# A change to a kernel

A Trainium2 kernel in raw Bass. Each change is traced through the code before it is run; then its result is given, and at the end why.

## The inputs

From the reference program:

~~~python
D_MODEL = 1024
BATCH = 1
SEQ = 256
DEPTH = 2
FOX_HEADS = 8
FOX_HEAD_DIM = 64
FOX_WIDTH = FOX_HEADS * FOX_HEAD_DIM
MLA_HEADS = 8
MLA_NOPE_DIM = 64
MLA_ROPE_DIM = 32
MLA_V_DIM = 64
MLA_WIDTH = MLA_HEADS * MLA_V_DIM
D_MIX = FOX_WIDTH + MLA_WIDTH
Q_LORA_RANK = 256
KV_LORA_RANK = 128
ROPE_THETA = 10000.0
IN_WIDTH = 3 * FOX_WIDTH + FOX_HEADS + Q_LORA_RANK + KV_LORA_RANK + MLA_ROPE_DIM
Q_BLOCK = 128
N_GROUPS = 8
EXPERTS_PER_GROUP = 4
N_EXPERTS = N_GROUPS * EXPERTS_PER_GROUP
TOP_K_IN_GROUP = 2
D_EXPERT = 256
EXPERT_BLOCK = 128
NORM_EPS = 1e-6
MIX_WIDTH = D_MODEL // 2
RET_HEAD_DIM = 128
RET_HEADS = MIX_WIDTH // RET_HEAD_DIM
RET_CHUNK = 128
ROPE_BASE = 10000.0
RWKV_HEAD_DIM = 64
RWKV_HEADS = MIX_WIDTH // RWKV_HEAD_DIM
DECAY_LORA = 64
AAA_LORA = 64
GATE_LORA = 128
CONV_WIDTH = 3
N_BRANCHES = 3
RET_COLS = 4 * MIX_WIDTH
RWKV_COLS = 3 * MIX_WIDTH + DECAY_LORA + AAA_LORA + GATE_LORA
CONV_COLS = 3 * MIX_WIDTH
N_GROUPS_2 = 4
TOP_K = 2
def setup_inputs(seed=0):
    out = dict(first_inputs(seed))
    for name, value in second_inputs(seed + 1).items():
        if name != "x":
            out[name + "_2"] = value
    return out
def setup_inputs(seed=0):
    import zlib
    import numpy as np
    out = dict(_drawn_inputs(seed))
    spreads = {}
    factors = {'q_norm': 2.889,
     'norm1_g_2': 3.206,
     'norm2_g_2': 3.994,
     'final_norm_g_2': 8.601,
     'b_ada_2': 2.672,
     'b_gate_2': 8.0,
     'ret_gn_g_2': 8.0,
     'rwkv_k_k_2': 17.804,
     'rwkv_gn_g_2': 29.979,
     'b_router_group_2': 22.755,
     'b_router_expert_2': 7.081}
    for name, (base, spread) in spreads.items():
        noise = np.random.default_rng([zlib.crc32(name.encode()), seed]).standard_normal(out[name].shape)
        drawn = base * np.exp(spread * noise) if base else spread * noise
        out[name] = __import__('jax').numpy.asarray(drawn.astype(out[name].dtype))
    for name, factor in factors.items():
        out[name] = (out[name] * factor).astype(out[name].dtype)
    return out
~~~

## The kernel

This version passes the check below. Parts that the changes do not touch are left out, as marked.

~~~python
from contextlib import ExitStack
import numpy as np
import concourse.bass as bass
from concourse import mybir
F32 = mybir.dt.float32
I32 = mybir.dt.int32
ALU = mybir.AluOpType
ACT = mybir.ActivationFunctionType
AX = mybir.AxisListType.X
P = 128
L = 2
T = 256
TT = T // P
D = 1024
KT = D // P
# ... lines 16 to 31 left out
RING = 6
SLOT = 4096
# ... lines 34 to 52 left out
        freq = np.float32(10000.0) ** (-np.arange(half, dtype=np.float32) / np.float32(half))
        put(f"freq{half}", np.tile(freq.astype(np.float32)[None, :], (P, 1)))
    lg = np.log1p(-np.exp2(-5.0 - np.arange(RH, dtype=np.float32))).astype(np.float32)
    rel = (p[None, :] - p[:, None]).astype(np.float32)
    scale = np.float32(P ** -0.5)
    put("ret_in", np.stack([np.where(rel >= 0, np.exp(lg[h] * np.maximum(rel, 0)), 0) * scale for h in range(RH)], 1))
    put("ret_k", np.exp(lg[None, :] * (P - 1 - p[:, None])) * scale)
    put("ret_q", np.exp(lg[None, :] * (p[:, None] + 1.0)))
    same = p[:, None] // CH == p[None, :] // CH
    put("before", same & (p[:, None] < p[None, :]))
    put("upto", same & (p[:, None] <= p[None, :]))
    put("after", same & (p[:, None] > p[None, :]))
    put("chunk", p[:, None] // CH == np.arange(NCH)[None, :])
    put("iota", np.tile(np.arange(1.0, 33.0)[None, :], (P, 1)))
    put("start", np.tile((np.arange(T) % CH == 0)[None, :], (P, 1)))
    put("inner", np.tile((np.arange(T) % CH != 0)[None, :], (P, 1)))
    return np.ascontiguousarray(np.concatenate(cols, 1))
CONST_TABLE = constants()
VEC1, VEC2, VECG = {}, {}, {}
VEC1_PARTS = [("attn_norm", 8), ("q_norm", 2), ("kv_norm", 1), ("fox_out_norm", 4), ("mla_out_norm", 4), ("ffn_norm", 8)]
VEC2_PARTS = [("norm1_g_2", 8), ("norm2_g_2", 8), ("b_ada_2", 48), ("ret_gn_g_2", 4), ("rwkv_mu_2", 14), ("rwkv_w0_2", 4),
              ("rwkv_a0_2", 4), ("rwkv_k_k_2", 4), ("rwkv_k_a_2", 4), ("rwkv_r_k_2", 4), ("rwkv_gn_g_2", 4),
              ("conv_w_2", 12), ("b_gate_2", 24)]
VECG_PARTS = [("final_norm", 8), ("final_norm_g_2", 8)]
for _table, _parts in ((VEC1, VEC1_PARTS), (VEC2, VEC2_PARTS), (VECG, VECG_PARTS)):
    _at = 0
    for _name, _n in _parts:
        _table[_name] = (_at, _at + _n)
        _at += _n
N1 = sum(n for _, n in VEC1_PARTS)
N2 = sum(n for _, n in VEC2_PARTS)
NV = sum(n for _, n in VECG_PARTS)
R1_N, R2_N = NG1 + NE, NG2 + NE
# ... lines 86 to 92 stand in the diff
    with ctx:
        def sb(name, shape, dt=F32):
            return ctx.enter_context(nc.sbuf_tensor(name, shape, dt))
        owners, layer_sems = [ctx], []
        def sem(name):
            s = owners[-1].enter_context(nc.semaphore(name))
            layer_sems.append(s)
            return s
        def step(eng, s):
            count = [0]
            def run(ins):
                count[0] += 1
                ins.then_inc(s, 1)
                eng.wait_ge(s, count[0])
            return run
        ring = sb("ring", [P, RING, SLOT])
        hT = sb("hT", [P, KT, T])
        xnT = sb("xnT", [P, KT, T])
        cst = sb("cst", [P, CONST_TABLE.shape[1]])
        vec = sb("vec", [P, max(N1, N2)])
        vecg = sb("vecg", [P, NV])
        row = sb("row", [1, 64])
        small = sb("small", [P, SMALL1])
        rope_tab = sb("rope_tab", [P, 2, TT, ROPE // 2])
        ret_tab = sb("ret_tab", [P, 2, TT, P // 2])
        arena = sb("arena", [P, 17920])
        mod = sb("mod", [P, 6 * KT])
        mod_sums = sb("mod_sums", [P, L, 6 * KT])
        gains = sb("gains", [P, 2, KT])
        offs = sb("offs", [P, 112], I32)
        meta = sb("meta", [P, 2], I32)
        spare = sb("spare", [P, 2])
        pc = sb("pc", [P, MT, TT * NCH])
        bank = [ctx.enter_context(nc.psum_tensor(f"bank{i}", [P, 512], F32)) for i in range(8)]
# ... lines 127 to 138 left out
        def ar(at, *shape, n=P):
            size = int(np.prod(shape))
            v = arena[0:n, at:at + size]
            if len(shape) == 2:
                v = v.rearrange("p (a b) -> p a b", a=shape[0])
            if len(shape) == 3:
                v = v.rearrange("p (a b c) -> p a b c", a=shape[0], b=shape[1])
            return v
        sets = [dict(loaded=[sem(f"w_loaded{i}_{s}") for s in range(RING)], used=sem(f"w_used{i}"), vec_in=sem(f"vec_in{i}")) for i in range(2)]
        turn = [0]
        def w_loaded(s):
            return sets[turn[0]]["loaded"][s]
        def w_used():
            return sets[turn[0]]["used"]
        def load(sp, n, src, width=SLOT):
            if n >= RING:
                sp.wait_ge(w_used(), n - RING + 1)
            sp.dma_start(ring[:, n % RING, 0:width], src).then_inc(w_loaded(n % RING), 16)
        def load_early(sp, n, src, width=SLOT):
            sp.dma_start(ring[:, n, 0:width], src).then_inc(sets[1 - turn[0]]["loaded"][n], 16)
        def arrived(pe, n):
            pe.wait_ge(w_loaded(n % RING), 16 * (n // RING + 1))
        def chunk(n, kt, width):
            return ring[:, n % RING, 0:kt * width].rearrange("p (k w) -> p k w", k=kt)
        def vectors_early(sp, model, l, i):
            vec_in = sets[i]["vec_in"]
            if model == 1:
                parts = ((vec[:, 0:N1], "vec1"), (row[:, 0:HEADS], "row1"), (small[:], "small1"))
            else:
                parts = ((vec[:, 0:N2], "vec2"), (row[:, 0:R2_N], "row2"), (small[:, 0:SMALL2], "small2"))
            for dest, name in parts:
                sp.dma_start(dest, dram[name][l]).then_inc(vec_in, 16)
        def first_chunks(model, l):
            if model == 1:
                return [(dram["w_in1"][l, n], SLOT) for n in range(3)] + [(dram["w_rest1"][l], KT * REST)] + [(dram["w_o1"][l, n], SLOT) for n in range(2)]
            return [(dram["w_conv2"][l, n], SLOT) for n in range(3)] + [(dram["w_in2"][l, n + 4], SLOT) for n in range(3)]
# ... lines 175 to 193 stand in the diff
            s_dve = sem("setup_dve")
            angles = sem("angles_ready")
            pos_i = arena[:, 0:2 * TT].bitcast(I32)
            pos_f = ar(8, 2 * TT)
            turns = ar(16, 2, TT, 80)
            turns_i = arena[:, 400:400 + 320].bitcast(I32)
            ang = ar(800, 2, TT, 80)
            ang2 = ar(1200, 2, TT, 80)
            neg = ar(1600, 2, TT, 80)
            half = (ROPE // 2, P // 2)
            with nc.Block() as block:
                @block.sync
                def _(sp):
                    sp.dma_start(cst[:], dram["consts"]).then_inc(in_loaded, 16)
                    sp.dma_start(hT[:], dram["x"]).then_inc(x_loaded, 16)
                    sp.dma_start(vecg[:], dram["vecg"]).then_inc(in_loaded, 16)
                    sp.dma_start(pos_i[:, 0:TT], dram["positions"]).then_inc(in_loaded, 16)
                    sp.dma_start(pos_i[:, TT:2 * TT], dram["positions_2"]).then_inc(in_loaded, 16)
                    sp.dma_start(c_all, dram["c_row"]).then_inc(c_loaded, 16)
                    vectors_early(sp, 1, 0, 0)
                    for n, (src, width) in enumerate(first_chunks(1, 0)[0:4]):
                        load(sp, n, src, width)
                @block.vector
                def _(dve):
                    then = step(dve, s_dve)
                    dve.wait_ge(in_loaded, 64)
                    then(nc.vector.tensor_copy(pos_f, pos_i))
                    for a in (ang, ang2):
                        then(nc.vector.memset(a, 0.0))
                    for w in range(2):
                        for t in range(TT):
                            then(nc.vector.tensor_scalar(ang[:, w, t, 0:half[w]], K(f"freq{half[w]}"),
# ... lines 226 to 249 left out
                def _(act):
                    act.wait_ge(c_loaded, 16)
                    nc.scalar.activation(c_all, c_all, ACT.Silu)
# ... lines 253 to 259 left out
        def norm_sems(tag):
            return tuple(sem(f"{tag}_{n}") for n in ("added", "sq", "sum", "root"))
        def norm_squares(act, sems, b, known=False):
            added, sq_ready, sum_ready, root_ready = sems
# ... lines 264 to 269 left out
            nc.scalar.activation(rstd, b[:, 0:T], ACT.Sqrt, scale=1.0 / D, bias=EPS).then_inc(root_ready, 1)
        def norm_sums(pe, sems, b, ks=range(KT)):
            added, sq_ready, sum_ready, root_ready = sems
# ... lines 273 to 276 left out
                    last.then_inc(sum_ready, 1)
        def norm_rstd(dve, sems):
            added, sq_ready, sum_ready, root_ready = sems
            dve.wait_ge(root_ready, 1)
            nc.vector.reciprocal(rstd, rstd)
        def norm_scale(dve, scaled, gain, dest):
            for k in range(KT):
                last = nc.vector.scalar_tensor_tensor(dest[:, k, :], hT[:, k, :], gain[:, k:k + 1], rstd, ALU.mult, ALU.mult)
                if scaled is not None:
                    last.then_inc(scaled, 1)
        def norm_shift(act, scaled, shifted, shift):
            for k in range(KT):
                act.wait_ge(scaled, k + 1)
                nc.scalar.activation(xnT[:, k, :], xnT[:, k, :], ACT.Identity, bias=shift[:, k:k + 1]).then_inc(shifted, 1)
        fqT, fkT = ar(0, 4, T), ar(1024, 4, T)
        fv = ar(2048, TT, MW)
        rest = ar(3072, TT, REST)
        latn = ar(3920, TT, QR + KVR)
        cqT, ckvT = ar(4688, 2, T), ar(5200, T)
        qS = ar(5456, TT, HEADS * QKD).rearrange("p t (h d) -> p t h d", d=QKD)
        kS = ar(6992, TT, HEADS * QKD).rearrange("p t (h d) -> p t h d", d=QKD)
        vS = ar(8528, TT, MW)
        qmT, kmT = ar(9552, HEADS, T, n=QKD), ar(11600, HEADS, T, n=QKD)
        mixT = ar(13648, KT, T)
        lf = ar(15696, TT, HEADS)
        uq = small[:, 0:2 * UQ_N].rearrange("p (k n) -> p k n", k=2)
        ukv = small[:, 2 * UQ_N:2 * UQ_N + UKV_N]
        wr1 = small[:, 2 * UQ_N + UKV_N:SMALL1].rearrange("p (k n) -> p k n", k=KT)
        def moe1_chunk(l, n):
            return dram["w_exp1"][l, n - MOE1]
        def project1(l, ada):
            scaled = sem("n1a_scaled")
            places = (4096, 8192)
# ... lines 310 to 317 stand in the diff
                    for n in range(MOE1, MOE1 + 4):
                        load(sp, n, moe1_chunk(l, n))
                @block.tensor
                def _(pe):
                    for n in range(2):
                        arrived(pe, n)
                        w = chunk(n, KT, MW)
                        for j in range(4):
                            for k in range(KT):
                                if n == 0 and j == 0:
                                    pe.wait_ge(scaled, k + 1)
                                last = nc.tensor.matmul(bank[2 * n + j // 2][:, T * (j % 2):T * (j % 2) + T], w[:, k, P * j:P * j + P],
                                                        xnT[:, k, :], start=k == 0, stop=k == KT - 1)
                        last.then_inc(w_used(), 1)
                    for n, width in ((2, MW), (3, REST)):
                        arrived(pe, n)
                        w = chunk(n, KT, width)
                        for t in range(TT):
                            o = bank[2 * n + t]
                            for k in range(KT):
                                last = nc.tensor.matmul(o[:, 0:width], xnT[:, k, P * t:P * t + P], w[:, k, :],
                                                        start=k == 0, stop=k == KT - 1)
                                if k == 0 and n == 3:
                                    nc.tensor.matmul(o[:, 0:HEADS], K("ones", 1), row[0:1, 0:HEADS], start=False, stop=False)
                        last.then_inc(w_used(), 1)
                dests = [fqT[:, 0:2], fqT[:, 2:4], fkT[:, 0:2], fkT[:, 2:4], fv[:, 0], fv[:, 1], rest[:, 0], rest[:, 1]]
                @block.scalar
                def _(act):
                    for b in (0, 2, 4, 6):
                        act.wait_ge(w_used(), b // 2 + 1)
                        nc.scalar.copy(dests[b], bank[b][:, 0:REST if b == 6 else 512])
                @block.vector
                def _(dve):
                    dve.wait_ge(sets[turn[0]]["vec_in"], 48)
# ... lines 352 to 359 stand in the diff
            for o, a, b in ((tmp[0], x1, cos), (tmp[1], x2, sin), (tmp[2], x2, cos)):
                nc.vector.tensor_tensor(o, a, b, ALU.mult)
            then(nc.vector.tensor_tensor(tmp[3], x1, sin, ALU.mult))
            nc.vector.tensor_tensor(x1, tmp[0], tmp[1], ALU.subtract)
            then(nc.vector.tensor_tensor(x2, tmp[2], tmp[3], ALU.add))
        def latents():
            sq_ready, ms_ready, root_ready, lat_ready, turned, lat_T, q_ready, kv_ready, kv_ready2, q_in_sbuf, forget_e, forget_l = (
                sem(f"lat_{n}") for n in ("sq", "ms", "root", "lat", "turned", "T", "q", "kv", "kv2", "qsb", "fe", "fl"))
            s_dve = sem("lat_dve")
            junk = ar(9552, QR)
            ss = ar(15712, 4)
            e = ar(15720, TT, HEADS)
            kr = rest[:, :, REST - ROPE:REST]
            kr1, kr2 = kr[:, :, 0:ROPE // 2], kr[:, :, ROPE // 2:ROPE]
            tmp = [ar(9900 + 256 * i, TT, HEADS * ROPE // 2).rearrange("p t (h d) -> p t h d", h=HEADS) for i in range(4)]
            tmpk = [ar(9900 + 32 * i, TT, ROPE // 2) for i in range(4)]
            fl = rest[:, :, 0:HEADS]
            with nc.Block() as block:
                @block.scalar
                def _(act):
                    for i in range(4):
                        t, lo, n = i % 2, (HEADS, HEADS + QR)[i // 2], (QR, KVR)[i // 2]
                        nc.scalar.activation(junk[:, 0:n], rest[:, t, lo:lo + n], ACT.Square, accum_out=ss[:, i:i + 1]).then_inc(sq_ready, 1)
                        act.wait_ge(sq_ready, i + 1)
                    act.wait_ge(ms_ready, 1)
                    nc.scalar.activation(ss, ss, ACT.Sqrt).then_inc(root_ready, 1)
                    act.wait_ge(forget_e, 1)
                    nc.scalar.activation(e, e, ACT.Exp, scale=-1.0).then_inc(forget_l, 1)
                    act.wait_ge(forget_l, 1)
                    nc.scalar.activation(e, e, ACT.Ln, bias=1.0).then_inc(forget_l, 1)
                    for t in range(TT):
                        act.wait_ge(q_ready, t + 1)
                        for g in range(2):
# ... lines 393 to 443 left out
        def turn_qk():
            turned = sem("qk_turned")
# ... lines 446 to 464 left out
        def attention():
            NH = 2 * HEADS
            COLS = P + T
            z_free, decay_ready, scores_ready, z_ready, top_ready, e_ready, r_ready, p_ready, p_turned, pT_ready, out_ready, out_taken = (
                sem(f"att_{n}") for n in ("zfree", "decay", "scores", "z", "top", "e", "r", "p", "turned", "pT", "out", "taken"))
            s_dve = sem("att_dve")
# ... lines 471 to 485 left out
            with nc.Block() as block:
# ... lines 487 to 555 left out
                        if i < NH:
                            softmax(i)
                        if 1 <= i <= NH:
                            finish(i - 1)
                        if i + 2 < HEADS:
                            decays(i + 2)
                        if i >= 4 and i % 2 == 0:
                            take((i - 4) // 2)
                @block.scalar
                def _(act):
                    def exps(h):
                        act.wait_ge(top_ready, h + 1)
                        for t, (a, b) in enumerate(parts):
                            nc.scalar.activation(zb[h % 3][:, a:b], zb[h % 3][:, a:b], ACT.Exp, bias=top[h % 2][:, t:t + 1],
                                                 accum_out=tot[h % 2][:, t:t + 1]).then_inc(e_ready, 1)
                    def to_sbuf(h):
                        act.wait_ge(p_turned, h + 1)
                        if h >= 2:
                            act.wait_ge(out_ready, h - 1)
                        nc.scalar.copy(pT[h % 2], bank[2 + h % 2][:, 0:COLS]).then_inc(pT_ready, 1)
                    for i in range(NH + 1):
                        if i < NH:
                            exps(i)
                        if i >= 1:
                            to_sbuf(i - 1)
        def head_rms_out(l, ada):
            sq_ready, sums_ready, log_ready, rstd_ready, mix_ready, proj_ready = (
                sem(f"mix_{n}") for n in ("sq", "sums", "log", "rstd", "ready", "proj"))
            norms = norm_sems("n1b")
            heads = ar(4096, KT, T)
            places = (0, 6144)
            out_bank = lambda j: bank[(4, 5, 6, 7, 1, 2, 3, 4)[j]]
            gain = vec[:, VEC1["fox_out_norm"][0]:VEC1["mla_out_norm"][1]]
# ... lines 589 to 596 stand in the diff
                def _(act):
                    nc.scalar.preload_act_table_set("natural_log_exp_and_others")
                    for b in range(4):
                        act.wait_ge(sums_ready, b + 1)
                        nc.scalar.activation(heads[:, 2 * b:2 * b + 2, :], bank[b][:, :].rearrange("p (a t) -> p a t", a=2), ACT.Ln, scale=1.0 / HD, bias=EPS).then_inc(log_ready, 1)
                        act.wait_ge(log_ready, b + 1)
                        nc.scalar.activation(heads[:, 2 * b:2 * b + 2, :], heads[:, 2 * b:2 * b + 2, :], ACT.Exp, scale=-0.5).then_inc(rstd_ready, 1)
                    norm_squares(act, norms, bank[0])
                @block.tensor
                def _(pe):
                    for b in range(4):
                        pe.wait_ge(sq_ready, b + 1)
                        nc.tensor.matmul(bank[b][:, :], K("blk64"), heads[:, 2 * b:2 * b + 2, :], start=True, stop=True).then_inc(sums_ready, 1)
                    for n in range(4, 6):
                        arrived(pe, n)
                        w = chunk(n, KT, MW)
                        for j in range(4):
                            if n == 5 and j == 3:
                                pe.wait_ge(norms[0], 1)
                            for k in range(KT):
                                if n == 4 and j == 0:
                                    pe.wait_ge(mix_ready, k + 1)
                                last = nc.tensor.matmul(out_bank(4 * (n - 4) + j)[:, 0:T], w[:, k, P * j:P * j + P], mixT[:, k, :],
                                                        start=k == 0, stop=k == KT - 1)
                            last.then_inc(w_used() if j == 3 else proj_ready, 1)
                            if n == 5 and j >= 2:
                                norm_sums(pe, norms, bank[0], range(4 * (j - 2), 4 * (j - 2) + 4))
                @block.vector
                def _(dve):
                    for b in range(4):
                        nc.vector.tensor_tensor(heads[:, 2 * b:2 * b + 2, :], mixT[:, 2 * b:2 * b + 2, :], mixT[:, 2 * b:2 * b + 2, :], ALU.mult).then_inc(sq_ready, 1)
                    for j in range(KT):
                        dve.wait_ge(rstd_ready, j // 2 + 1)
                        nc.vector.scalar_tensor_tensor(mixT[:, j, :], mixT[:, j, :], gain[:, j:j + 1], heads[:, j, :], ALU.mult,
                                                       ALU.mult).then_inc(mix_ready, 1)
# ... lines 632 to 639 stand in the diff
                                dve.wait_ge(w_used(), n + 1)
                            nc.vector.tensor_tensor(hT[:, j, :], hT[:, j, :], out_bank(j)[:, 0:T], ALU.add).then_inc(norms[0], 1)
                    norm_rstd(dve, norms)
        qt, kt_, vt = (ar(1024 * i, TT, MW) for i in range(3))
        sgT = ar(3072, MT, T)
        mixed = ar(4096, 14, T)
        rT, kT, vT = (ar(4096 + 1024 * i, MT, T) for i in range(3))
        lowT = ar(7168, 2, T)
        convT = [ar(7680 + 1024 * i, MT, T) for i in range(3)]
        y_ret, y_rwkv, y_conv = (ar(10752 + 1024 * i, MT, T) for i in range(3))
        lora_wa, lora_g = small[:, 0:MW], small[:, MW:2 * MW]
        wr2 = small[:, 2 * MW:2 * MW + KT * R2_N].rearrange("p (k n) -> p k n", k=KT)
        def load2(sp, l, n):
            if n < RWKV:
                load(sp, n, dram["w_conv2"][l, n - CONV])
            elif n < LORA:
                load(sp, n, dram["w_in2"][l, n - RWKV + 4])
            elif n == LORA:
                load(sp, n, dram["w_low2"][l], KT * 2 * P)
            elif n < MERGE:
                load(sp, n, dram["w_in2"][l, n - RET])
            elif n < OUT2:
                load(sp, n, dram["w_merge2"][l, n - MERGE])
            elif n < MOE2:
                load(sp, n, dram["w_o2"][l, n - OUT2])
            else:
                load(sp, n, dram["w_exp2"][l, n - MOE2])
        qd, kd = ar(15872, RH, P), ar(16384, RH, P)
        def halves(x):
            v = x.rearrange("p t (h d) -> p t h d", h=RH)
            return v[:, :, :, 0:64], v[:, :, :, 64:P]
        def project2(l):
            s_dve = sem("p2_dve")
            before = ar(13824, 14, T)
            mu, cw = V2("rwkv_mu_2"), V2("conv_w_2")
            taken = [sem("p2_act_taken"), sem("p2_dve_taken")]
            scaled, shifted = sem("n2a_scaled"), sem("n2a_shifted")
# ... lines 677 to 687 left out
            with nc.Block() as block:
                @block.sync
                def _(sp):
                    for n in range(RING, MERGE + RING):
# ... lines 692 to 724 left out
                def _(dve):
# ... lines 726 to 757 left out
                    then(nc.vector.tensor_tensor(mod[:], mod_sums[:, l, :], V2("b_ada_2"), ALU.add))
# ... lines 759 to 772 left out
        def retention(l):
            turned, qk_ready, s_ready, st_ready, o_ready, o_taken = (sem(f"ret_{n}") for n in ("turned", "qk", "s", "st", "o", "taken"))
# ... lines 775 to 818 left out
        def head_norm(tag, y, sq, sums, n, eps, gain, finish):
            mean_ready, flat, sq_ready, var_ready, log_ready, rstd_ready = (sem(f"{tag}_{x}") for x in ("mean", "flat", "sq", "var", "log", "rstd"))
            s_dve = sem(f"{tag}_dve")
# ... lines 822 to 860 left out
        def rwkv_inputs():
            low_ready, lora_ready, s_ready, a_ready, kk_ready, sq_ready, ss_ready, ms_ready, log_ready, kn_ready, cum_ready, ex_in, rk_ready, rk_sum = (
                sem(f"wkv_{n}") for n in ("low", "lora", "s", "a", "kk", "sq", "ss", "ms", "log", "kn", "cum", "exin", "rk", "rksum"))
            s_dve = sem("wkv_dve")
# ... lines 865 to 870 left out
            with nc.Block() as block:
                @block.scalar
                def _(act):
                    nc.scalar.preload_act_table(ACT.Sigmoid)
                    nc.scalar.activation(lowT[0:64, 0, :], lowT[0:64, 0, :], ACT.Tanh).then_inc(low_ready, 1)
                    nc.scalar.activation(lowT[:, 1, :], lowT[:, 1, :], ACT.Sigmoid).then_inc(low_ready, 1)
                    act.wait_ge(kk_ready, 1)
                    nc.scalar.activation(sq, khT, ACT.Square).then_inc(sq_ready, 1)
                    for j in range(MT):
                        act.wait_ge(lora_ready, 1)
                        nc.scalar.activation(wT[:, j, :], bank[j // 2][:, T * (j % 2):T * (j % 2) + T], ACT.Sigmoid, bias=V2("rwkv_w0_2")[:, j:j + 1]).then_inc(s_ready, 1)
                    for j in range(MT):
                        act.wait_ge(lora_ready, 2)
                        nc.scalar.activation(aT[:, j, :], bank[2 + j // 2][:, T * (j % 2):T * (j % 2) + T], ACT.Sigmoid, bias=V2("rwkv_a0_2")[:, j:j + 1]).then_inc(a_ready, 1)
# ... lines 885 to 949 left out
        def rwkv_turn():
            turned = sem("wkvt_turned")
# ... lines 952 to 974 left out
        def rwkv_solve():
            mats, masked, akv_ready, x_ready, sq_done, pow_ready, x_prod, fin_ready, fin_taken, y_set = (
                sem(f"sol_{n}") for n in ("mats", "masked", "akv", "x", "sqr", "pow", "xprod", "fin", "taken", "yset"))
            s_dve = sem("sol_dve")
# ... lines 979 to 1079 left out
        def rwkv_chain():
            gh_ready, gh_taken, next_ready, state_ready, y_ready, y_taken = (
                sem(f"chn_{n}") for n in ("gh", "taken", "next", "state", "y", "ytaken"))
            s_dve = sem("chn_dve")
# ... lines 1084 to 1120 left out
                    pe.wait_ge(y_taken, NCH)
                    products(1, 1)
                    chain(1)
                @block.vector
                def _(dve):
                    then = step(dve, s_dve)
                    nc.vector.memset(S[0], 0.0).then_inc(state_ready, 1)
                    blocks = K("blk64").unsqueeze(1).broadcast_to([P, 2, P])
                    for t in range(TT):
                        if t:
                            dve.wait_ge(state_ready, NCH * t + 1)
                        for f in range(2):
                            dve.wait_ge(gh_ready, 2 * t + f + 1)
                            for c in range(NCH):
                                o = bank[4 * f + c][:, :].rearrange("p (q k s) -> p q k s", q=2, k=2)
                                nc.vector.tensor_tensor(G[f][:, :, c, :], o[:, :, 0, :], blocks, ALU.mult)
                                last = nc.vector.tensor_tensor(H[f][:, :, c, :], o[:, :, 1, :], blocks, ALU.mult)
                            then(last)
                            nc.vector.tensor_tensor(H[f], H[f], pc[:, 2 * f:2 * f + 2, NCH * t:NCH * t + NCH].unsqueeze(3).broadcast_to([P, 2, NCH, P]), ALU.mult)
                            flat = G[f].rearrange("p q c s -> p (q c) s")
                            nc.vector.tensor_tensor(flat, flat, K("ident").unsqueeze(1).broadcast_to([P, 2 * NCH, P]), ALU.add).then_inc(gh_taken, 1)
                        dve.wait_ge(gh_taken, 2 * t + 2)
                        for c in range(NCH):
                            n = NCH * t + c
                            dve.wait_ge(next_ready, n + 1)
                            for q in range(4):
                                last = nc.vector.scalar_tensor_tensor(S[(n + 1) % 2][:, q, :], s_bank[:, P * q:P * q + P], pc[:, q, n:n + 1], H[q // 2][:, q % 2, c, :], ALU.mult, ALU.add)
                            last.then_inc(state_ready, 1)
                            dve.wait_ge(y_ready, n + 1)
                            ys = y_rwkv[:, :, P * t + CH * c:P * t + CH * c + CH]
                            nc.vector.tensor_tensor(ys, ys, y_bank[:, 0:4 * CH].rearrange("p (q s) -> p q s", q=4), ALU.add).then_inc(y_taken, 1)
        merged = ar(14848, KT, T)
# ... lines 1153 to 1165 stand in the diff
                        n = MERGE + 3 * i
                        for d in range(KT):
                            m = KT * i + d
                            if d % 4 == 0:
                                arrived(pe, n + d // 4)
                            if m >= 8:
                                pe.wait_ge(taken, m - 7)
                            w = chunk(n + d // 4, KT, MW)
                            for k in range(KT):
                                last = nc.tensor.matmul(bank[m % 8][:, 0:T], w[:, k, P * (d % 4):P * (d % 4) + P], xnT[:, k, :], start=k == 0, stop=k == KT - 1)
                            if d % 4 == 3:
                                last.then_inc(w_used(), 1)
                            if d == 0:
                                arrived(pe, n + 2)
                            w = chunk(n + 2, MT, D)
                            for k in range(MT):
                                last = nc.tensor.matmul(bank[m % 8][:, T:2 * T], w[:, k, P * d:P * d + P], ys[i][:, k, :], start=k == 0, stop=k == MT - 1)
# ... lines 1183 to 1188 stand in the diff
                            if d < KT - 1:
                                act.wait_ge(pair_ready, (KT - 1) * i + d + 1)
                            else:
                                act.wait_ge(w_used(), MERGE + 3 * i + 3)
                            if m >= 4:
                                act.wait_ge(taken, m - 3)
                            nc.scalar.activation(sg[:, m % 4, :], bank[m % 8][:, 0:T], ACT.Sigmoid, bias=V2("b_gate_2")[:, m:m + 1]).then_inc(gate_ready, 1)
# ... lines 1196 to 1203 stand in the diff
                        else:
                            nc.vector.tensor_tensor(tmp[:, m % 2, :], sg[:, m % 4, :], bank[m % 8][:, T:2 * T], ALU.mult).then_inc(taken, 1)
                            dve.wait_ge(taken, m + 1)
                            then(nc.vector.tensor_tensor(merged[:, d, :], merged[:, d, :], tmp[:, m % 2, :], ALU.add))
        def project_out2(l):
            proj_ready = sem("o2_proj")
            out_bank = lambda d: bank[(0, 1, 2, 3, 5, 6, 7, 0)[d]]
            norms = norm_sems("n2b")
            with nc.Block() as block:
                @block.sync
                def _(sp):
                    for n in range(MOE2 + 4, MOE2 + RING):
                        load2(sp, l, n)
                @block.tensor
                def _(pe):
                    for n in range(OUT2, OUT2 + 2):
                        arrived(pe, n)
                        w = chunk(n, KT, MW)
                        for j in range(4):
                            if n > OUT2 and j == 3:
                                pe.wait_ge(norms[0], 1)
                            for k in range(KT):
                                last = nc.tensor.matmul(out_bank(4 * (n - OUT2) + j)[:, 0:T], w[:, k, P * j:P * j + P], merged[:, k, :],
                                                        start=k == 0, stop=k == KT - 1)
                            last.then_inc(w_used() if j == 3 else proj_ready, 1)
                        norm_sums(pe, norms, bank[4], range(2) if n == OUT2 else range(2, KT))
                @block.scalar
                def _(act):
                    norm_squares(act, norms, bank[4])
                @block.vector
                def _(dve):
                    for d in range(KT):
                        if d % 4 < 3:
                            dve.wait_ge(proj_ready, d // 4 * 3 + d % 4 + 1)
                        else:
                            dve.wait_ge(w_used(), OUT2 + d // 4 + 1)
# ... lines 1240 to 1253 left out
        xtok = ar(0, TT, D)
# ... lines 1255 to 1257 left out
        Yw = ar(4608, D)
# ... lines 1259 to 1263 left out
        def moe(tag, feed, n0, f, wr, ng, bias_row, gain, shift, gate_col, after):
# ... lines 1265 to 1270 left out
            logits_ready, gs_ready, ge_ready, zs_ready, ze_ready, tok_turned, tok_taken, sel_ready, rank_ready, tables_ready = (
                sem(f"{tag}_{n}") for n in ("logits", "gs", "ge", "zs", "ze", "turned", "ttaken", "sel", "rank", "tables"))
            s_dve = sem(f"{tag}_dve")
            scaled, lgT_ready, lg_turned = (sem(f"{tag}_{n}") for n in ("scaled", "lgT", "lgturned"))
            shifted = sem(f"{tag}_shifted") if shift is not None else scaled
            norms = norm_sems("nx")
            onehot_ready, low_gathered, high_gathered, low_taken, high_taken, silu_ready, hid_made, hid_turned, hidT_ready, gw_ready, gw_turned, gwT_ready, y1_done, y1_taken, y0_taken, sum_ready = (
                sem(f"{tag}_{n}") for n in ("onehot", "xlow", "xhigh", "xlowtaken", "xhightaken", "silu", "hid", "hidturned", "hidT", "gw", "gwturned", "gwT", "y1", "y1taken", "y0taken", "sum"))
# ... lines 1279 to 1295 left out
            def slot(n):
                return (n0 + n) % RING
# ... lines 1298 to 1303 left out
            with nc.Block() as block:
                @block.sync
                def _(sp):
                    def fetch(q, n):
                        sp.dma_start(ring[:, slot(n), :], feed(q, n)).then_inc(w_loaded(slot(n)), 16)
                    for n in range(RING, per_turn):
                        sp.wait_ge(w_used(), n0 + n - RING + 1)
# ... lines 1311 to 1314 left out
                    if per_turn == RING:
                        for q in range(1, NQ):
                            last_item = sp.value_load(offs[0:1, LAST_AT + q - 1:LAST_AT + q], min_val=0, max_val=ITEMS * per_turn)
                            for n in range(RING):
# ... lines 1319 to 1321 left out
                    else:
                        n_items = items(sp)
                        with sp.Fori(1, n_items) as it:
                            q = sp.value_load(offs[0:1, bass.ds(QUAD_AT + it, 1)], min_val=0, max_val=NQ - 1)
                            for n in range(per_turn):
                                sp.wait_ge(w_used(), it * per_turn + (n0 + n - RING + 1))
                                fetch(q, n)
                        past_end = n_items * per_turn
                    if after:
                        ahead = first_chunks(*after)
                        for n in range(RING):
                            sp.wait_ge(w_used(), past_end + (n0 + n - RING + 1))
                            load_early(sp, slot(n), *ahead[slot(n)])
                @block.tensor
                def _(pe):
# ... lines 1337 to 1383 left out
                    def item(it, more, first_item=False):
                        if first_item:
                            loads = 0
                        elif per_turn == RING:
                            loads = pe.value_load(offs[0:1, bass.ds(LOADS_AT + it, 1)], min_val=0, max_val=16 * NQ)
                        else:
                            loads = it * (16 * per_turn // RING)
                        def here(n):
                            pe.wait_ge(w_loaded(slot(n)), loads + 16 * ((n0 + n) // RING + 1))
# ... lines 1393 to 1423 left out
                        for j in range(ft):
                            n = n_gu + j
                            here(n)
                            for half, o in ((1, y1_bank), (0, y0_bank)):
                                for e in range(QUAD):
                                    at = D * e + MW * half
# ... lines 1430 to 1444 left out
                def _(act):
# ... lines 1446 to 1469 left out
                    def item(it, more):
# ... lines 1471 to 1478 left out
                        nc.scalar.copy(Yw[:, MW:D], y1_bank[:, :]).then_inc(y1_taken, 1)
# ... lines 1480 to 1618 left out
        def store():
            scaled, stored = sem("nf2_scaled"), sem("out_stored")
# ... lines 1621 to 1631 left out
        for l in range(L):
            with ExitStack() as stack:
                owners.append(stack)
                layer_sems.clear()
                ada = ada_sems()
                project1(l, ada)
# ... lines 1638 to 1640 left out
                head_rms_out(l, ada)
                moe("e1", lambda q, n: dram["w_exp1"][l, 6 * q + n], MOE1, F1, wr1, NG1, None, V1("ffn_norm"), None, None, (1, 1) if l + 1 < L else (2, 0))
# ... lines 1643 to 1645 left out
        for l in range(L):
            with ExitStack() as stack:
# ... lines 1648 to 1659 left out
                moe("e2", lambda q, n: dram["w_exp2"][l, q * 12 + n], MOE2, F2, wr2, NG2, row[0:1, 0:R2_N], gains[:, 1, :], mod[:, 24:32], mod[:, 40:48], (2, l + 1) if l + 1 < L else None)
# ... lines 1661 to 1674 left out
def by_rows(w):
    l, ne, k, n = w.shape
    kk = SLOT // (4 * n)
    w = w.reshape(l, ne // 4, 4, k // (kk * P), kk, P, n)
    return np.moveaxis(w, (2, 3, 4, 5), (5, 2, 4, 3)).reshape(l, ne // 4, k // (kk * P), P, SLOT)
def packed(parts, inputs, layered=True):
    return np.concatenate([columns(inputs[n].reshape(L, -1) if layered else inputs[n].reshape(-1)) for n, _ in parts], -1)
def layouts(i):
# ... lines 1683 to 1689 left out
    a["row1"] = i["b_f"].reshape(L, 1, HEADS)
# ... lines 1691 to 1694 left out
    a["w_exp1"] = np.concatenate([by_rows(np.concatenate([i["w_gate"], i["w_up"]], -1)), by_rows(i["w_down"])], 2).reshape(L, -1, P, SLOT)
    w2 = i["w_in_2"]
    a["vec2"] = packed(VEC2_PARTS, i)
    a["row2"] = np.concatenate([i["b_router_group_2"], i["b_router_expert_2"]], -1).reshape(L, 1, R2_N)
    ada = i["w_ada_2"].reshape(L, D, -1, 4, P)
    a["w_ada2"] = np.moveaxis(ada, 1, -1).swapaxes(2, 3).reshape(L, -1, P, SLOT)
    a["c_row"] = np.broadcast_to(i["c_2"].reshape(1, D), (P, D))
# ... lines 1702 to 1704 left out
    gates = in_chunks(i["w_gate_2"]).reshape(L, 3, 2, P, SLOT)
    a["w_merge2"] = np.concatenate([gates, tiled(i["w_branch_2"])[:, :, None]], 2).reshape(L, 9, P, SLOT)
# ... lines 1707 to 1709 left out
    a["w_exp2"] = np.concatenate([by_rows(i[f"w_exp_{n}_2"]) for n in ("gate", "up", "down")], 2).reshape(L, -1, P, SLOT)
    return {k: np.ascontiguousarray(v) for k, v in a.items()}
def kernel(**inputs):
# ... lines 1713 to 1716 left out
    dram = {n: nc.dram_tensor(f"in_{n}", a.shape, mybir.dt.from_np(a.dtype), kind="ExternalInput").ap() for n, a in arrays.items()}
    out = nc.dram_tensor("out", (P, KT, T), F32, kind="ExternalOutput").ap()
    build(nc, dram, out)
    r = run_bass_kernel_spmd(nc, [{f"in_{n}": a for n, a in arrays.items()}], core_ids=[0])
    y = np.asarray(r.results[0]["out"])
    return np.ascontiguousarray(np.moveaxis(y, 0, 1).reshape(D, T).T).reshape(1, T, D)
~~~

## The check

Each version is built for the chip and then run in the instruction-level simulator with its race detector on. The run must end, and the outputs must be finite and agree with the reference within bounds. A version can fail by a data race, a semaphore race, a deadlock, NaN or inf, wrong values, a read of memory that it has not written, or a refusal by the build. The simulator fills memory that was never written with NaN and refuses most reads of bytes that still belong to an earlier tile.

## Change 1, to the kernel above

~~~diff
--- before.py
+++ after.py
@@ -86,7 +86,7 @@
 SMALL1 = 2 * UQ_N + UKV_N + KT * R1_N
 SMALL2 = 2 * MW + KT * R2_N
 CONV, RWKV, LORA, RET, MERGE, OUT2, MOE2 = 0, 3, 6, 7, 11, 20, 22
-ADA1, ADA2 = 8, 4
+ADA_CHUNKS, ADA_P1, ADA_HEADS = 12, 4, 2
 MOE1 = 6
 def build(nc, dram, out):
     ctx = ExitStack()
@@ -175,19 +175,21 @@
         c_all = ar(15744, D)
         def ada_sems():
             return [sem(f"ada_in{i}") for i in range(2)], sem("ada_used")
-        def ada_load(sp, sems, l, i, places):
+        def ada_load(sp, sems, l, ch, i, places):
             ada_in, ada_used = sems
             if i >= 2:
                 sp.wait_ge(ada_used, i - 1)
-            sp.dma_start(ar(places[i % 2], SLOT), dram["w_ada2"][l, i]).then_inc(ada_in[i % 2], 16)
-        def ada_dots(dve, sems, l, i, places):
+            sp.dma_start(ar(places[i % 2], SLOT), dram["w_ada2"][l, ch]).then_inc(ada_in[i % 2], 16)
+        def ada_dots(dve, sems, l, ch, i, places, c, js=range(4)):
             ada_in, ada_used = sems
-            dve.wait_ge(ada_in[i % 2], 16 * (i // 2 + 1))
-            for j in range(4):
+            if js[0] == 0:
+                dve.wait_ge(ada_in[i % 2], 16 * (i // 2 + 1))
+            for j in js:
                 w = ar(places[i % 2] + D * j, D)
-                last = nc.vector.scalar_tensor_tensor(w, w, 1.0, c_all, ALU.mult, ALU.mult,
-                                                      accum_out=mod_sums[:, l, 4 * i + j:4 * i + j + 1])
-            last.then_inc(ada_used, 1)
+                last = nc.vector.scalar_tensor_tensor(w, w, 1.0, c, ALU.mult, ALU.mult,
+                                                      accum_out=mod_sums[:, l, 4 * ch + j:4 * ch + j + 1])
+            if j == 3:
+                last.then_inc(ada_used, 1)
         def setup():
             in_loaded, x_loaded, c_loaded = sem("in_loaded"), sem("x_loaded"), sem("c_loaded")
             sums = norm_sems("n1a0")
@@ -310,8 +312,8 @@
             with nc.Block() as block:
                 @block.sync
                 def _(sp):
-                    for i in range(ADA1):
-                        ada_load(sp, ada, l, i, places)
+                    for i in range(ADA_P1):
+                        ada_load(sp, ada, 0, ADA_P1 * l + i, i, places)
                     if l == 0:
                         for n in range(4, 6):
                             load(sp, n, *first_chunks(1, 0)[n])
@@ -352,8 +354,8 @@
                     norm_scale(dve, scaled, V1("attn_norm"), xnT)
                     for b in (1, 3, 5, 7):
                         if b < 7:
-                            for i in ((0, 1, 2), (3, 4, 5), (6, 7))[b // 2]:
-                                ada_dots(dve, ada, l, i, places)
+                            for i in ((0, 1), (2,), (3,))[b // 2]:
+                                ada_dots(dve, ada, 0, ADA_P1 * l + i, i, places, c_all)
                         dve.wait_ge(w_used(), b // 2 + 1)
                         nc.vector.tensor_copy(dests[b], bank[b][:, 0:REST if b == 7 else 512])
         def rotate(then, x1, x2, cos, sin, tmp):
@@ -589,8 +591,8 @@
             with nc.Block() as block:
                 @block.sync
                 def _(sp):
-                    for i in range(ADA1, ADA1 + ADA2):
-                        ada_load(sp, ada, l, i, places)
+                    for i in range(ADA_HEADS):
+                        ada_load(sp, ada, 0, L * ADA_P1 + ADA_HEADS * l + i, ADA_P1 + i, places)
                     for n in range(MOE1 + 4, MOE1 + 6):
                         load(sp, n, moe1_chunk(l, n))
                 @block.scalar
@@ -632,8 +634,9 @@
                     for n in range(4, 6):
                         for i in range(4):
                             j = 4 * (n - 4) + i
-                            if j in (0, 1, 3, 5):
-                                ada_dots(dve, ada, l, ADA1 + (0, 1, 3, 5).index(j), places)
+                            if j in (1, 3):
+                                a = j // 2
+                                ada_dots(dve, ada, 0, L * ADA_P1 + ADA_HEADS * l + a, ADA_P1 + a, places, c_all)
                             if i < 3:
                                 dve.wait_ge(proj_ready, 3 * (n - 4) + i + 1)
                             else:
@@ -1153,13 +1156,24 @@
         def merge(l):
             pair_ready, gate_ready, taken, s_dve = sem("mrg_pair"), sem("mrg_gate"), sem("mrg_taken"), sem("mrg_dve")
             ys = (y_ret, y_rwkv, y_conv)
+            ada, c_in, c_ready = ada_sems(), sem("mrg_c"), sem("mrg_cready")
+            ahead = l + 1 < L
+            places, c_raw, c_now = (512, 4608), ar(8704, D), ar(9728, D)
             sg = ar(13824, 4, T)
             tmp = ar(0, 2, T)
             with nc.Block() as block:
                 @block.sync
                 def _(sp):
+                    if ahead:
+                        sp.dma_start(c_raw, dram["c_row"]).then_inc(c_in, 16)
                     for n in range(MERGE + RING, OUT2 + RING):
+                        if ahead:
+                            i = n - MERGE - RING
+                            ada_load(sp, ada, l + 1, i, i, places)
                         load2(sp, l, n)
+                    if ahead:
+                        for i in range(OUT2 - MERGE, ADA_CHUNKS):
+                            ada_load(sp, ada, l + 1, i, i, places)
                 @block.tensor
                 def _(pe):
                     for i in range(3):
@@ -1183,6 +1197,9 @@
                             last.then_inc(w_used() if d == KT - 1 else pair_ready, 1)
                 @block.scalar
                 def _(act):
+                    if ahead:
+                        act.wait_ge(c_in, 16)
+                        nc.scalar.activation(c_now, c_raw, ACT.Sigmoid).then_inc(c_ready, 1)
                     for i in range(3):
                         for d in range(KT):
                             m = KT * i + d
@@ -1196,8 +1213,14 @@
                 @block.vector
                 def _(dve):
                     then = step(dve, s_dve)
+                    if ahead:
+                        dve.wait_ge(c_ready, 1)
+                        then(nc.vector.tensor_tensor(c_now, c_now, c_raw, ALU.mult))
                     for m in range(3 * KT):
                         d = m % KT
+                        if ahead:
+                            i = m // 2
+                            ada_dots(dve, ada, l + 1, i, i, places, c_now, range(2 * (m % 2), 2 * (m % 2) + 2))
                         dve.wait_ge(gate_ready, m + 1)
                         if m < KT:
                             nc.vector.tensor_tensor(merged[:, d, :], sg[:, m % 4, :], bank[m % 8][:, T:2 * T], ALU.mult).then_inc(taken, 1)
~~~

### Trace

1. Hunks in order.
- Constants: `ADA1, ADA2 = 8, 4` becomes `ADA_CHUNKS, ADA_P1, ADA_HEADS = 12, 4, 2`.
- `ada_load` and `ada_dots` gain a chunk index `ch` apart from the slot counter `i`. The dots also gain a vector `c` and a column range `js`, with the wait only when `js[0] == 0` and the increment only when `j == 3`. Touched: `mod_sums`, `ada_in`, `ada_used`.
- `project1`: four loads and dots for model-2 layer 0, arena 4096 and 8192.
- `head_rms_out`: two loads at arena 0 and 6144, with dots at j = 1 and 3.
- `merge`: five new semaphores; arena 512, 4608, 8704 and 9728; a `c_row` DMA; twelve loads; a Sigmoid on ACT; a multiply and 24 half-dots on DVE.

2. Is every column of `mod_sums` written before it is read? `project1` uses `ADA_P1 * l + i`: l=0 gives chunks 0 to 3, l=1 gives 4 to 7. `head_rms_out` uses `L * ADA_P1 + ADA_HEADS * l + a`: l=0 gives 8 and 9, l=1 gives 10 and 11. All go to row 0, 48 columns. `merge(0)` has `i = m // 2` for m = 0..23, so chunks 0..11 to row 1, columns `4*ch+j`. The reader, `mod_sums[:, l, :]` in `project2(l)`, meets row 0 after both model-1 layers and row 1 after `merge(0)`. Load and dot name the same chunk at each place. Complete.

3. Slot counters in model 1. The semaphores are made per layer by `ada = ada_sems()`. In `project1`, load i=2 waits `ada_used >= 1` and i=3 waits 2. The dots run i = 0, 1 at b=1, then i=2 at b=3 and i=3 at b=5, waiting 16, 16, 32, 32 on their parity semaphores. Four increments result. In `head_rms_out` the loads have i=4 and 5, waiting 3 and 4, already met. The dots wait 48 on `ada_in[0]` (loads 0, 2, 4) and 48 on `ada_in[1]` (1, 3, 5). `j in (1, 3)` with `a = j // 2` gives a=0 and 1. Closed.

4. Model-1 places. `project1` occupies 4096 to 12288; the evacuation destinations end at 3072 + 2*424 = 3920. `head_rms_out` occupies 0 to 4096 and 6144 to 10240; `heads` is 4096 to 6144 and `mixT` starts at 13648. `c_all` at 15744 to 16768 was already needed at l=1 by `project1(1)` in the passing code, and the same span of layers uses it now. No new requirement on it.

5. Is `c_all` usable in `merge`? It is not: `kd` covers 16384 to 16896 and `qd` 15872 to 16384, and `merged` is 14848 to 16896. The change instead reloads `c_row` into `c_raw`. Layout: `tmp` 0 to 512, place 0 is 512 to 4608, place 1 is 4608 to 8704, `c_raw` 8704 to 9728, `c_now` 9728 to 10752, `y_ret` from 10752, `y_conv` ends at 13824, `sg` 13824 to 14848. The ranges meet edge to edge and do not overlap. Among the arrays formerly there are q, k, v, `sgT`, `mixed`, r/k/v, `lowT` and `convT`; of the arena, the printed merge lines read only `ys`, `sg`, `tmp`, `merged` and the new ranges. The call order between `project2` and `merge` is left out, but `merge` consumes all three outputs, so their producing blocks precede it.

6. The new activation. SP's first instruction increments `c_in` by 16; ACT waits 16, writes `c_now = Sigmoid(c_raw)` and increments `c_ready`. DVE waits 1 and multiplies by `c_raw`; the DMA is ordered through ACT. x times sigmoid(x) is Silu, matching setup's `ACT.Silu`. Does the first dot read a stale `c_now`? The Trainium skill's Vector engine page says that the pipeline drain does not make same-engine read-after-write safe. Here `then(...)` increments `s_dve` and waits, so the product has landed. Operands are fp32 SBUF tensors, all starting at partition 0, so no quadrant mismatch arises.

7. Half-dots. At m=0 `js` is range(0,2): `js[0] == 0`, so it waits `ada_in[0] >= 16`, does columns 0 and 1, ends with j=1, no increment. At m=1 `js` is range(2,4): no wait, columns 2 and 3, j=3, increment. Is reuse of the slot guarded when the increment sits only on j=3? Load i=2 waits `ada_used >= 1`; the four dots are on one VectorE queue, which the Trainium skill's PSUM page calls strict FIFO, and the j=3 one is last. Load i+2 on a parity semaphore is issued only after dot i, hence after load i's 16. The DMA page's warning about two transfers in flight on one semaphore is therefore answered.

8. Does interleaving the loads on SP create a cycle? SP order is ada0, load 17, ada1, load 18, ... ada8, load 25, then ada9, ada10, ada11. `load` of n waits `w_used >= n-5`. PE reaches w_used 12 at m=3, 13 and 14 at m=7, 15 at m=11, 16 and 17 at m=15, 18 at m=19, 19 and 20 at m=23. PE's m waits `taken >= m-7`.

9. First trips: DVE at m=2 needs ada1, behind load 17 (w_used 12, PE m=3, free of `taken`). m=4 needs ada2: load 18 (13, PE m=7, free) and `ada_used >= 1` from m=1. m=6 needs ada3: load 19 (14) and `ada_used >= 2` from m=3. At m=8, ada4 is behind load 20: w_used 15, PE m=11, `taken >= 4`, while DVE has produced 8.

10. Middle and last: m=10 needs load 21 (16, PE m=15, `taken >= 8`; 10 exist). m=12 needs load 22 (17, same). m=14 needs load 23 (18, PE m=19, `taken >= 12`; 14 exist). m=16 needs ada8 behind load 24: w_used 19, PE m=23, `taken >= 16`. At the top of m=16 DVE has finished m=0..15, so exactly 16 exist. This is met with no margin. PE's weights for m=16..23 are chunks 17, 18, 19, already loaded by then. m=18 needs ada9 behind load 25 (20, PE m=23) and `ada_used >= 8` from m=15. ada10 needs 9 from m=17 and is used at m=20; ada11 needs 10 from m=19 and is used at m=22.

11. Does ACT close a loop? Its gate for m waits `pair_ready` or `w_used` 14, 17, 20, and `taken >= m-3`; for m=15 that is 12, produced by DVE before m=15. PE waits for ACT only through `taken` and through load 19, which SP queues behind ada2's `ada_used >= 1`: DVE gives that at m=1, and PE needs chunk 19 only at m=16, after `taken >= 9`. No cycle.

12. Last layer: `ahead` is false at l=1, so the new semaphores are only allocated and nothing touches row 2. Five semaphores are added to a layer whose printed names come to somewhat over a hundred with the ring's, below the 256 on the core, of which some are reserved. The clearing lines are left out, but every new DMA has been waited on: dots i=10 and 11 wait 96 on each parity, covering all twelve.

13. Weighing: no fault was found. The riskiest access is SP's ada8 behind load 24, closed by `pe.wait_ge(taken, m - 7)` asking 16 at m=23 when DVE has made exactly 16. Residual risk lies in the left-out arena users across `merge`. Forecast: the version passes.

Verdict before the run: it passes the check (chance of passing: 89 in 100).

### Result

The version passed the check. It also gave the right result on a Trainium2 chip.

## Why change 1 passed

A near version failed with a data race:

~~~text
PsumBankConflict: PSUM bank conflict (core 0): DVE READ(bank5) and the earlier PE WRITE(bank5) both use PSUM bank 5, partitions 0-31, and nothing orders them: the earlier instruction is PE instruction #312 and engine DVE is only synchronized with PE instructions through #304.
Prior Instruction I-1139 :  PE Matmult out=[dt.float32@bank5_set:[[512, 128], [1, 256]]] in=[dt.float32@arena_set+15440:[[17920, 128], [1, 256]], dt.float32@ring_set+20096:[[24576, 128], [1, 128]]] start_tensor_calc=False stop_tensor_calc=True tile_size=(128, 128) tile_position=(0, 0)  update:S[mix_proj]++1
[cut]
~~~

From that version to this one:

~~~diff
--- before.py
+++ after.py
@@ -636,6 +636,6 @@
                             j = 4 * (n - 4) + i
                             if j in (1, 3):
-                                i = j // 2
-                                ada_dots(dve, ada, 0, L * ADA_P1 + ADA_HEADS * l + i, ADA_P1 + i, places, c_all)
+                                a = j // 2
+                                ada_dots(dve, ada, 0, L * ADA_P1 + ADA_HEADS * l + a, ADA_P1 + a, places, c_all)
                             if i < 3:
                                 dve.wait_ge(proj_ready, 3 * (n - 4) + i + 1)
@@ -1219,5 +1219,5 @@
                     for m in range(3 * KT):
                         d = m % KT
-                        if ahead and 2 <= m:
+                        if ahead:
                             i = m // 2
                             ada_dots(dve, ada, l + 1, i, i, places, c_now, range(2 * (m % 2), 2 * (m % 2) + 2))
~~~

The easiest break is in `head_rms_out`. The DVE loop variable `i` chooses the wait guarding the read of `out_bank(j)`: `dve.wait_ge(proj_ready, 3 * (n - 4) + i + 1)` for `i < 3`, otherwise `w_used()`. The passing version names the chunk index `a = j // 2`, so `i` survives.

The near version wrote `i = j // 2`. At j=1 that makes `i` 0, so DVE waits for `proj_ready` 1 instead of 2 and then reads `out_bank(1)`, bank 5. The message fits. The PE write has arena offset 15440 = 13648 + 7*256, the last k, and ring offset 20096 = 4*4096 + 7*512 + 128, which is slot 4, j=1. DVE is synchronized through #304, eight matmuls short of #312, the last of j=1. The DVE reader is not named; it is likely the `hT` add. By the same code j=3 would wait for `proj_ready` 2 instead of `w_used` 5 (not run to that point).

The deciding rule is the message's: DVE may not read a PSUM bank before PE's write to it is ordered. The PSUM page says the same of two engines in one bank and quadrant.

The near version's `2 <= m` would also leave chunk 0's four columns of row 1 undotted; no run shows its effect.

The trace in hindsight. The forecast was right. Steps 8 to 11 rightly close the new `merge` ordering: ada8 follows load 24, which needs `w_used` 19 at m=23, whose `taken` 16 DVE has just produced. Steps 2, 3, 5 and 7 recount correctly. Step 3 gap: it checked that a is 0 and 1, but not that `i` still selects `proj_ready` or `w_used` below; the near version failed just there. Step 12's "somewhat over a hundred" counts printed semaphore names only, and its clearing lines and the call order in step 5 rested on left-out lines; the pass shows that the semaphores suffice and that these lines hold for the checker, though it does not give the total, and the chip run gave the right result.

To carry over. When a change computes a new index inside a loop, check that it does not reuse the loop variable that a later line in the same body uses to choose a semaphore threshold guarding a PSUM read.
